# A change to a kernel

A Trainium2 kernel in Tile. Each change is traced through the code before it is run; then its result is given, and at the end why.

## The inputs

From the reference program:

~~~python
D_MODEL = 2048
BATCH = 1
SEQ = 256
DEPTH = 2
CHUNK = 64
N_A = DEPTH // 2
N_B = DEPTH - N_A
GDN_HEADS = 16
GDN_DK = 128
GDN_DV = 128
GDN_CONV = 4
GDN_QK_DIM = GDN_HEADS * GDN_DK
GDN_V_DIM = GDN_HEADS * GDN_DV
GDN_IN_DIM = 2 * GDN_QK_DIM + 2 * GDN_V_DIM + 2 * GDN_HEADS
DIFF_HEADS = 8
DIFF_DH = 128
DIFF_QK_DIM = DIFF_HEADS * 2 * DIFF_DH
DIFF_V_DIM = DIFF_HEADS * 2 * DIFF_DH
Q_BLOCK = 128
D_FF = 5632
FFN_CONV = 3
EPS = 1e-6
kernel_name = 'yoco_gdn_diffattn_convffn_trunk'
_drawn_inputs = setup_inputs
def setup_inputs(seed: int = 0) -> dict:
    key = jax.random.key(seed)
    ks = jax.random.split(key, 24)
    f32 = jnp.float32
    def dense(k, shape, fan_in):
        return jax.random.normal(k, shape, f32) * (fan_in ** -0.5)
    def gain(k, shape):
        return 1.0 + 0.02 * jax.random.normal(k, shape, f32)
    dt = jnp.exp(jax.random.uniform(ks[9], (N_A, GDN_HEADS), f32, math.log(1e-3), math.log(1e-1)))
    return {
        'x': jax.random.normal(ks[0], (BATCH, SEQ, D_MODEL), f32),
        'norm_mix_pre': gain(ks[1], (DEPTH, D_MODEL)),
        'norm_mix_post': gain(ks[2], (DEPTH, D_MODEL)),
        'norm_ffn_pre': gain(ks[3], (DEPTH, D_MODEL)),
        'norm_ffn_post': gain(ks[4], (DEPTH, D_MODEL)),
        'gdn_w_in': dense(ks[5], (N_A, D_MODEL, GDN_IN_DIM), D_MODEL),
        'gdn_conv_w': dense(ks[6], (N_A, GDN_CONV, 2 * GDN_QK_DIM + GDN_V_DIM), GDN_CONV),
        'gdn_a_log': jnp.log(jax.random.uniform(ks[7], (N_A, GDN_HEADS), f32, 1.0, 16.0)),
        'gdn_dt_bias': dt + jnp.log(-jnp.expm1(-dt)),
        'gdn_norm_w': gain(ks[8], (N_A, GDN_DV)),
        'gdn_w_out': dense(ks[10], (N_A, GDN_V_DIM, D_MODEL), GDN_V_DIM),
        'kv_norm_w': gain(ks[11], (D_MODEL,)),
        'w_kv': dense(ks[12], (D_MODEL, DIFF_QK_DIM + DIFF_V_DIM), D_MODEL),
        'diff_w_q': dense(ks[13], (N_B, D_MODEL, DIFF_QK_DIM), D_MODEL),
        'diff_lq1': 0.1 * jax.random.normal(ks[14], (N_B, DIFF_DH), f32),
        'diff_lk1': 0.1 * jax.random.normal(ks[15], (N_B, DIFF_DH), f32),
        'diff_lq2': 0.1 * jax.random.normal(ks[16], (N_B, DIFF_DH), f32),
        'diff_lk2': 0.1 * jax.random.normal(ks[17], (N_B, DIFF_DH), f32),
        'diff_subln_w': gain(ks[18], (N_B, 2 * DIFF_DH)),
        'diff_w_o': dense(ks[19], (N_B, DIFF_V_DIM, D_MODEL), DIFF_V_DIM),
        'ffn_w_up': dense(ks[20], (DEPTH, D_MODEL, 2 * D_FF), D_MODEL),
        'ffn_conv_w': dense(ks[21], (DEPTH, FFN_CONV, D_FF), FFN_CONV),
        'ffn_conv_b': 0.01 * jax.random.normal(ks[22], (DEPTH, D_FF), f32),
        'ffn_w_down': dense(ks[23], (DEPTH, D_FF, D_MODEL), D_FF),
    }
def setup_inputs(seed=0):
    import zlib
    import numpy as np
    out = dict(_drawn_inputs(seed))
    spreads = {}
    factors = {'norm_ffn_post': 3.147,
     'kv_norm_w': 13.01,
     'diff_subln_w': 41.512,
     'ffn_conv_b': 6.321,
     'diff_lq1': 2.889,
     'diff_lk1': 2.897}
    for name, (base, spread) in spreads.items():
        noise = np.random.default_rng([zlib.crc32(name.encode()), seed]).standard_normal(out[name].shape)
        drawn = base * np.exp(spread * noise) if base else spread * noise
        out[name] = __import__('jax').numpy.asarray(drawn.astype(out[name].dtype))
    for name, factor in factors.items():
        out[name] = (out[name] * factor).astype(out[name].dtype)
    return out
~~~

## The kernel

This version passes the check below.

~~~python
import math
import numpy as np
import concourse.bass as bass
import concourse.tile as tile
from concourse import mybir
F32 = mybir.dt.float32
BF16 = mybir.dt.bfloat16
F32R = mybir.dt.float32r
AF = mybir.ActivationFunctionType
ALU = mybir.AluOpType
AX = mybir.AxisListType
P = 128
D = 2048
S = 256
KD = D // P
NH = 16
DFF = 5632
NF = DFF // P
AH = 8
EPS = 1e-6
RAW, HI, LO = 4, 4, 4
LAG = 1
AHEAD = 5
FLIP = 3
WARM = 8
EARLY = 8
SIDE = 2
WP_AFTER = 7
UM_LAG, BACK_AT, MERGE_AT = 11, 31, 17
NEG = -1.0e30
LAMBDA_INIT = 0.8 - 0.6 * math.exp(-0.3)
PSUM = bass.MemoryType.PSUM
DRAM = bass.MemoryType.DRAM
def trunk(tc, a, out):
    nc = tc.nc
    with (
        tc.tile_pool(name="const", bufs=1) as cst,
        tc.tile_pool(name="stream", bufs=1) as stp,
        tc.tile_pool(name="big", bufs=15) as bigp,
        tc.tile_pool(name="res", bufs=1) as resp,
        tc.tile_pool(name="tmp", bufs=2) as tmp,
        tc.tile_pool(name="mm", bufs=4, space=PSUM) as mmp,
        tc.tile_pool(name="ax", bufs=4, space=PSUM) as axp,
        tc.tile_pool(name="scr", bufs=1, space=DRAM) as scr,
    ):
        Trunk(nc, tc, a, out, cst, stp, bigp, resp, tmp, mmp, axp, scr).run()
class Lazy:
    def __init__(self, trunk, name):
        self.trunk, self.name, self.tiles = trunk, name, {}
    def __getitem__(self, i):
        if i not in self.tiles:
            self.tiles[i] = self.trunk.q(f"{self.name}_{i}")
        return self.tiles[i]
class Split:
    def __init__(self, trunk, nk, name):
        self.trunk, self.name, self.nk, self.tiles = trunk, name, nk, {}
    def both(self, k):
        i = k // 4
        if i not in self.tiles:
            self.tiles[i] = self.trunk.q(f"{self.name}_{i}", F32R)
        b = (k % 4) * 512
        return self.tiles[i][:, b:b + 512]
    def hi(self, k):
        return self.both(k)[:, 0:256]
    def lo(self, k):
        return self.both(k)[:, 256:512]
    def lhs(self, k, tt):
        x = self.both(k)
        return x[:, tt * P:(tt + 1) * P], x[:, 256 + tt * P:256 + (tt + 1) * P]
class Trunk:
    def __init__(self, nc, tc, a, out, cst, stp, bigp, resp, tmp, mmp, axp, scr):
        self.nc, self.tc, self.a, self.out = nc, tc, a, out
        self.cst, self.stp, self.bigp, self.resp, self.tmp = cst, stp, bigp, resp, tmp
        self.mmp, self.axp, self.scr = mmp, axp, scr
        self.due, self.ahead = [], []
    def q(self, name, dtype=F32):
        return self.bigp.tile([P, 2048], dtype, tag="R", name=name)
    def qs(self, n, name, dtype=F32):
        return [self.q(f"{name}_{i}", dtype) for i in range(n)]
    def split(self, nk, name):
        return Split(self, nk, name)
    def ax(self, name):
        return self.axp.tile([P, 512], F32, tag="ax", name=name)
    def mm(self, name):
        return self.mmp.tile([P, 512], F32, tag="mm", name=name)
    def t(self, shape, name, tag, bufs=2, dtype=F32):
        return self.tmp.tile(shape, dtype, tag=tag, name=name, bufs=bufs)
    def constants(self):
        nc, cst, a = self.nc, self.cst, self.a
        self.ident = cst.tile([P, P], F32, name="ident")
        self.ones = cst.tile([P, P], F32, name="ones")
        nc.gpsimd.memset(self.ones, 1.0)
        nc.gpsimd.memset(self.ident, 0.0)
        nc.gpsimd.affine_select(
            out=self.ident, in_=self.ident, compare_op=ALU.not_equal, fill=1.0,
            base=0, pattern=[[-1, P]], channel_multiplier=1,
        )
        self.nhalf = cst.tile([P, 32], F32, name="nhalf")
        nc.gpsimd.memset(self.nhalf, -0.5)
        self.amask = cst.tile([P, S], F32, name="amask")
        nc.gpsimd.memset(self.amask, 0.0)
        nc.gpsimd.memset(self.amask[0:64, 192:256], NEG)
        def load(name, shape):
            x = cst.tile(shape, F32, name=f"c_{name}")
            nc.sync.dma_start(x, a[name])
            return x
        self.c = {
            "cols": load("cols", [P, 6, KD]),
        }
    def constants_rest(self):
        nc, cst, a = self.nc, self.cst, self.a
        def load(name, shape):
            x = cst.tile(shape, F32, name=f"c_{name}")
            nc.sync.dma_start(x, a[name])
            return x
        self.c |= {
            "gconv": load("gconv", [P, 48, 4]),
            "fconv": load("fconv", [P, 2, NF, 4]),
            "gates": load("gates", [P, 4]),
        }
        lam4 = self.t([P, 4, P], "lam4", "xx", bufs=3)
        nc.sync.dma_start(lam4, a["lams"].partition_broadcast(P))
        self.lam = cst.tile([P, 1], F32, name="lam")
        pr = self.t([P, 2, P], "lampr", "c256")
        nc.vector.tensor_tensor(pr, lam4[:, 0:4:2, :], lam4[:, 1:4:2, :], op=ALU.mult)
        sm = self.t([P, 2], "lamsm", "sm2")
        nc.vector.tensor_reduce(sm, pr, axis=AX.X, op=ALU.add)
        ex = self.t([P, 2], "lamex", "sm2")
        nc.scalar.activation(ex, sm, AF.Exp)
        nc.vector.tensor_tensor(self.lam, ex[:, 0:1], ex[:, 1:2], op=ALU.subtract)
        nc.vector.tensor_scalar(self.lam, self.lam, LAMBDA_INIT, None, op0=ALU.add)
        self.subw = cst.tile([P, 2], F32, name="subw")
        nc.vector.tensor_scalar(self.subw, self.c["gates"][:, 2:4], 1.0 - LAMBDA_INIT, None, op0=ALU.mult)
    def rsqrt(self, dst, src, scale):
        nc = self.nc
        n = dst.free_size()
        nc.gpsimd.tensor_scalar(dst, src, scale, EPS, op0=ALU.mult, op1=ALU.add)
        nc.gpsimd.tensor_tensor(dst, dst, self.nhalf[:, :n], op=ALU.pow)
    def after_halves(self, n, fn):
        self.due.append([n, fn])
    def raw(self, src, name):
        raw = self.stp.tile([P, 1024], F32, tag="raw", bufs=RAW, name=f"raw_{name}")
        if src is not None:
            self.nc.sync.dma_start(raw, src)
        return raw
    def half(self, src, name, apart=False):
        nc = self.nc
        for d in self.due:
            d[0] -= 1
            if d[0] < 0:
                d[1]()
        self.due = [d for d in self.due if d[0] >= 0]
        cut = 2 if self.ahead else 1
        raw = self.ahead.pop(0) if self.ahead else self.raw(src, name)
        if apart:
            x = self.q(f"held_{name}", F32R)
            hi, lo = x[:, 0:1024], x[:, 1024:2048]
        else:
            hi = self.stp.tile([P, 1024], F32R, tag="hi", bufs=HI, name=f"hi_{name}")
            lo = self.stp.tile([P, 1024], F32R, tag="lo", bufs=LO, name=f"lo_{name}")
        for i in range(cut):
            c = slice(i * 1024 // cut, (i + 1) * 1024 // cut)
            nc.scalar.copy(hi[:, c], raw[:, c])
            nc.vector.tensor_tensor(lo[:, c], raw[:, c], hi[:, c].bitcast(F32), op=ALU.subtract)
        return hi, lo
    def wstat(self, srcs, xT, name, early=0):
        ps = [self.mm(f"ps_{name}_{i}") for i in range(len(srcs))]
        for hf in range(2):
            parts = [self.half(src[hf], f"{name}_{i}_{hf}") for i, src in enumerate(srcs)]
            ks = range(hf * 8, hf * 8 + 8)
            self.wstat_half(ps, parts, list(range(hf * 8, hf * 8 + 8)), xT, early)
        return ps
    def wstat_half(self, ps, parts, ks, xT, early):
        nc = self.nc
        def high(k, i, tt=None):
            x, to = xT.both(k), ps[i]
            if tt is not None:
                x, to = (y.rearrange("p (a t) -> p a t", a=2)[:, :, tt * P:(tt + 1) * P] for y in (x, to))
            nc.tensor.matmul(to, parts[i][0][:, k % 8 * P:(k % 8 + 1) * P], x, start=(k == 0 and tt != 1), stop=False)
        def low(k, i):
            nc.tensor.matmul(ps[i][:, 256:512], parts[i][1][:, k % 8 * P:(k % 8 + 1) * P], xT.hi(k), start=False, stop=(k == KD - 1))
        each = [(k, i) for k in ks for i in range(len(ps))]
        ahead = [x for x in each if x[0] < early]
        for tt in range(2):
            for k, i in ahead:
                high(k, i, tt)
        for x in ahead:
            low(*x)
        rest = each[len(ahead):]
        for j in range(0, len(rest), 2):
            for x in rest[j:j + 2]:
                high(*x)
            for x in rest[j:j + 2]:
                low(*x)
    def wstats(self, srcs, xT, first, name):
        for o in self.wstat([srcs[i] for i in range(first)], xT, f"{name}_f", EARLY):
            yield o
        for i in range(first, srcs.shape[0]):
            yield self.wstat([srcs[i]], xT, f"{name}_{i}")[0]
    def add_halves(self, dst, ps, name, rows=slice(0, P), scaled=True):
        nc = self.nc
        c = self.t([P, S], f"c_{name}", "c256")
        nc.scalar.copy(c[rows], ps[rows, 256:512])
        nc.vector.tensor_tensor(dst, ps[rows, 0:256], c[rows], op=ALU.add)
        if scaled:
            nc.vector.tensor_tensor(dst, dst, self.rb[rows], op=ALU.mult)
    def xstat(self, src, nk, xT, evac, name, ahead=0):
        for nb in range(4):
            ps = [self.mm(f"ps_{name}_{nb}_{tt}") for tt in range(2)]
            n = nk // 2
            late = ahead if nb == 3 else 0
            held = []
            for kg in range(n):
                held.append((kg, self.half(src[nb, kg], f"{name}_{nb}_{kg}", apart=kg >= n - min(late, 4))))
                if kg < n - late:
                    for tt in range(2):
                        self.xstat_piece(ps[tt], xT, tt, held, nk)
                    held = []
            if not late or self.last:
                for tt in range(2):
                    self.xstat_piece(ps[tt], xT, tt, held, nk)
                    evac(nb, tt, ps[tt])
                continue
            self.xstat_piece(ps[0], xT, 0, held, nk)
            evac(nb, 0, ps[0])
            with self.tc.manual_schedule(engines={mybir.EngineType.PE}):
                self.xstat_piece(ps[1], xT, 1, held[:FLIP], nk)
                self.enter_first()
                self.xstat_piece(ps[1], xT, 1, held[FLIP:], nk)
            evac(nb, 1, ps[1])
    def xstat_piece(self, ps, xT, tt, held, nk):
        nc = self.nc
        for kg, (hi, lo) in held:
            for kk in range(2):
                k = kg * 2 + kk
                w = slice(kk * 512, (kk + 1) * 512)
                xh, xl = xT.lhs(k, tt)
                nc.tensor.matmul(ps, xh, hi[:, w], start=(k == 0), stop=False)
                nc.tensor.matmul(ps, xh, lo[:, w], start=False, stop=False)
                nc.tensor.matmul(ps, xl, hi[:, w], start=False, stop=(k == nk - 1))
    def square(self, tt, q):
        junk = self.t([P, 512], "jk", "junk", dtype=BF16)
        self.nc.scalar.activation(junk, self.h[:, tt, q * 512:(q + 1) * 512], AF.Square, accum_out=self.ssh[:, tt, q:q + 1])
    def flip(self, ps, at, k, tt):
        self.nc.tensor.transpose(ps[:, at:at + P], self.h[:, tt, k * P:(k + 1) * P], self.ident)
    def in_order(self):
        E = mybir.EngineType
        return self.tc.manual_schedule(engines={E.PE, E.DVE, E.Activation})
    def pair(self, name):
        return [self.ax(f"{name}_{i}") for i in range(2)]
    def enter_first(self):
        wi, xT, name, keep = self.entry
        with self.in_order():
            self.update(0, 0, 512)
            self.update(0, 512, 512)
            ps = self.pair(f"t0_{name}")
            for k in range(EARLY):
                self.flip(ps[k % 2], k // 2 * P, k, 0)
            for k in range(EARLY):
                self.put(xT, k, ps[k % 2][:, k // 2 * P:(k // 2 + 1) * P], wi, 0)
            if keep is not None:
                for i in range(2):
                    self.keep_half(keep, ps, i, 0)
            self.update(0, 1024, 512)
            self.update(0, 1536, 512)
    def keep_half(self, keep, ps, i, tt):
        dst = keep[0].rearrange("p (k i t) -> p k i t", i=2, t=S)[:, :, i, tt * P:(tt + 1) * P]
        self.nc.scalar.copy(dst, ps[i].rearrange("p (k t) -> p k t", t=P))
    def enter(self):
        nc = self.nc
        wi, xT, name, keep = self.entry
        split = EARLY if self.rp[0] is not None else 0
        with self.in_order():
            quads, sq = {}, list(range(8))
            def first(i):
                if i < 4 and i * 4 >= split:
                    quads[i] = self.pair(f"tr_{name}_{i}")
                    for j in range(4):
                        self.flip(quads[i][j % 2], j // 2 * S, i * 4 + j, 0)
            first(split // 4)
            self.update(1, 0, 256)
            for i in range(4):
                if i * 4 < split and i % 2 == 0:
                    ps = self.pair(f"t1_{name}_{i}")
                for e in range(2):
                    c = i * 512 + (e + 1) * 256
                    if c == 1536 and self.rp[0] is not None:
                        self.weigh(3, 1)
                    if c < D:
                        self.update(1, c, 256)
                    for j in (2 * e, 2 * e + 1):
                        k = i * 4 + j
                        if k < split:
                            self.flip(ps[k % 2], k // 2 * P, k, 1)
                        else:
                            self.flip(quads[i][j % 2], j // 2 * S + P, k, 1)
                    for j in (2 * e, 2 * e + 1):
                        k = i * 4 + j
                        if k < split:
                            self.put(xT, k, ps[k % 2][:, k // 2 * P:(k // 2 + 1) * P], wi, 1)
                        else:
                            self.put(xT, k, quads[i][j % 2][:, j // 2 * S:(j // 2 + 1) * S], wi)
                    if e == 0 and i * 4 >= split:
                        first(i + 1)
                    if split and (i >= 2 or e == 1):
                        self.square(*divmod(sq.pop(0), 4))
                if keep is not None:
                    for j in range(2):
                        if i * 4 >= split:
                            dst = keep[i // 2][:, i % 2 * 1024:(i % 2 + 1) * 1024].rearrange("p (k i t) -> p k i t", i=2, t=S)
                            nc.scalar.copy(dst[:, :, j, :], quads[i][j].rearrange("p (k t) -> p k t", t=S))
                        elif i * 4 + 4 == split:
                            self.keep_half(keep, ps, j, 1)
            for x in sq:
                self.square(*divmod(x, 4))
        self.r = self.t([P, 2], f"r_{name}", "rr")
        s1 = self.t([P, 2], f"s1_{name}", "sm1", bufs=4)
        nc.vector.tensor_reduce(s1, self.ssh, axis=AX.X, op=ALU.add)
        self.rsqrt(self.r, s1, 1.0 / D)
        pb = self.ax(f"rb_{name}")
        for tt in range(2):
            dg = self.t([P, P], f"dg_{name}{tt}", "jd")
            nc.vector.tensor_scalar(dg, self.ident, self.r[:, tt:tt + 1], None, op0=ALU.mult)
            nc.tensor.matmul(pb[:, tt * P:(tt + 1) * P], self.ones, dg, start=True, stop=True)
        self.rb = self.t([P, S], f"rb_{name}", "rb", bufs=1)
        nc.vector.tensor_copy(self.rb, pb[:, 0:256])
    def put(self, xT, k, src, wi, tt=None):
        nc = self.nc
        w = self.c["cols"][:, wi, k:k + 1]
        hi, lo = xT.hi(k), xT.lo(k)
        if tt is not None:
            hi, lo = (x[:, tt * P:(tt + 1) * P] for x in (hi, lo))
        nc.scalar.activation(hi, src, AF.Copy, scale=w)
        nc.vector.scalar_tensor_tensor(lo, src, w, hi.bitcast(F32), op0=ALU.mult, op1=ALU.subtract)
    def begin_post(self, which, name):
        self.mw = self.qs(2, f"mw_{name}")
        self.wp = self.q(f"wp_{name}")
        self.after_halves(WP_AFTER, lambda wp=self.wp: self.nc.sync.dma_start(wp, self.a["post"][which:which + 1, :].partition_broadcast(P)))
        self.ssp = self.t([P, 2, 4], f"ssp_{name}", "ss8")
    def evac_post(self, nb, tt, ps):
        nc = self.nc
        junk = self.t([P, 512], f"jp_{nb}_{tt}", "junk", dtype=BF16)
        nc.scalar.activation(junk, ps, AF.Square, accum_out=self.ssp[:, tt, nb:nb + 1])
        if nb == 3:
            s1 = self.t([P, 1], f"q1_{tt}", "sm1", bufs=4)
            nc.vector.tensor_reduce(s1, self.ssp[:, tt, :], axis=AX.X, op=ALU.add)
            self.rp[tt] = self.t([P, 1], f"qr_{tt}", "sm1b", bufs=4)
            self.rsqrt(self.rp[tt], s1, 1.0 / D)
        self.weigh = lambda nb, tt, ps=ps: nc.vector.tensor_tensor(
            self.mw[tt][:, nb * 512:(nb + 1) * 512], ps, self.wp[:, nb * 512:(nb + 1) * 512], op=ALU.mult)
        if nb < 3 or tt == 0 or self.last:
            self.weigh(nb, tt)
        if nb == 3 and tt == 0:
            self.ssh = self.t([P, 2, 4], "ssh", "ss8")
            if self.last:
                for q in range(4):
                    self.update(0, q * 512, 512)
    def update(self, tt, c, n):
        if self.rp[tt] is not None:
            sl = slice(c, c + n)
            return self.nc.vector.scalar_tensor_tensor(self.h[:, tt, sl], self.mw[tt][:, sl], self.rp[tt], self.h[:, tt, sl], op0=ALU.mult, op1=ALU.add)
    def gdn(self):
        nc, a = self.nc, self.a
        self.constants()
        self.rp = [None, None]
        self.ssh = self.t([P, 2, 4], "ssh", "ss8")
        xT = self.split(KD, "xT_in")
        first = [a["w_in"][64], a["w_in"][16], a["w_in"][0]]
        def load(q):
            sl = slice(q * 512, (q + 1) * 512)
            for tt in range(2):
                nc.sync.dma_start(self.h[:, tt, sl], a["x"][tt * P:(tt + 1) * P, sl])
        warm = self.mm("warm")
        for _ in range(WARM):
            nc.tensor.matmul(warm[:, 0:P], self.ones, self.ones, start=True, stop=True)
        self.ahead = [self.raw(None, f"first{i}") for i in range(3)]
        for i in range(2):
            load(i)
            for src, raw in zip(first, self.ahead):
                c = slice(i * 512, (i + 1) * 512)
                nc.sync.dma_start(raw[:, c], src[0][:, c])
        load(2)
        load(3)
        self.entry = (0, xT, "in", None)
        self.enter()
        self.constants_rest()
        gate, *qk = self.wstat(first, xT, "in")
        ma1 = self.qs(4, "ma1")
        ma2 = self.qs(2, "ma2")
        szt = self.qs(2, "sz")
        MA1 = [ma1[h // 4].rearrange("p (h a i) -> p h a i", h=4, a=2)[:, h % 4] for h in range(NH)]
        MA2 = [ma2[h // 8].rearrange("p (h a i) -> p h a i", h=8, a=2)[:, h % 8] for h in range(NH)]
        SZ = [szt[h // 8][:, (h % 8) * S:(h % 8 + 1) * S] for h in range(NH)]
        beta = self.gates_and_decays(gate, ma1, ma2, szt)
        g = {n: self.cst.tile([P, 2, NH], F32, name=n) for n in ("ssk", "ssq", "cc", "negc", "rbt", "rq")}
        dram = lambda n, shape: self.scr.tile(shape, F32, name=n)
        self.um, self.uc = dram("um_d", [P, 32, 32]), dram("uc_d", [P, 32])
        self.ut, self.un = dram("ut_d", [P, 32, 32]), dram("un_d", [P, 32, 32])
        late = []
        def multiply(h, kq):
            self.products(h, kq, MA1, MA2, g)
            if h % 4 == 3:
                self.after_halves(UM_LAG, lambda: self.units_out(h // 4, ma1, ma2))
        for h in range(NH):
            if h > 0:
                qk = self.wstat([a["w_in"][16 + h]], xT, f"k{h}")
            kq = self.t([P, 2, S], f"kq{h}", "xx", bufs=3)
            self.conv_silu(kq[:, 0, :], qk[0], 16 + h)
            if h > 0:
                qk.append(self.wstat([a["w_in"][h]], xT, f"q{h}")[0])
            self.conv_silu(kq[:, 1, :], qk[1], h)
            late.append((h, kq))
            if len(late) > LAG:
                multiply(*late.pop(0))
        for x in late:
            multiply(*x)
        cc, negc, rb, rq = g["cc"], g["negc"], g["rbt"], g["rq"]
        nc.vector.tensor_scalar(cc, g["ssk"], EPS, None, op0=ALU.add)
        nc.vector.reciprocal(cc, cc)
        nc.vector.tensor_tensor(cc, cc, beta, op=ALU.mult)
        nc.vector.tensor_scalar(negc, cc, -1.0, None, op0=ALU.mult)
        t128 = self.qs(2, "t128")
        T128 = [t.rearrange("p (h i) -> p h i", h=NH) for t in t128]
        units = self.q("units")
        pt = self.ax("cT_ps")
        nc.tensor.transpose(pt[0:32, 0:P], cc.rearrange("p a h -> p (a h)"), self.ident)
        cT = self.t([32, P], "cT", "jq")
        nc.vector.tensor_copy(cT, pt[0:32, 0:P])
        def scales():
            for p in range(2):
                nc.sync.dma_start(
                    self.uc[p * 64:(p + 1) * 64].rearrange("(b h) i -> h b i", b=4),
                    cT[p * NH:(p + 1) * NH].rearrange("h (b i) -> h b i", b=4))
        def eliminate():
            self.back = self.eliminate(cT, T128, units)
            fl = lambda x: x.rearrange("p a h -> p (a h)")
            self.rsqrt(fl(rb), fl(g["ssk"]), 1.0)
            nc.gpsimd.tensor_tensor(rb, rb, beta, op=ALU.mult)
            self.rsqrt(fl(rq), fl(g["ssq"]), 1.0)
            nc.gpsimd.tensor_scalar(rq, rq, P ** -0.5, None, op0=ALU.mult)
        self.after_halves(UM_LAG, scales)
        self.after_halves(UM_LAG + 2, eliminate)
        self.after_halves(BACK_AT, lambda: self.back[0]())
        self.after_halves(BACK_AT + 2, lambda: self.back[1]())
        oT = self.split(KD, "oT_gdn")
        late, heads, n = [], [], 0
        for kind, h in [("z", h) for h in range(NH)] + [("v", h) for h in range(NH)]:
            if n == MERGE_AT:
                self.merge(ma1, ma2, cc, T128, units)
            n += 1
            ps = self.wstat([a["w_in"][(48 if kind == "z" else 32) + h]], xT, f"{kind}{h}")[0]
            if kind == "z":
                s = self.t([P, S], f"zs{h}", "s256")
                self.add_halves(s, ps, f"z{h}")
                nc.scalar.activation(SZ[h], s, AF.Silu)
            else:
                vT = self.t([P, S], f"vT{h}", "vT", bufs=3)
                self.conv_silu(vT, ps, 32 + h)
                late.append((h, vT))
            while n > MERGE_AT and len(late) > 1:
                heads.append(self.head(*late.pop(0), MA1, MA2, T128, negc, rb, rq))
                if len(heads) > 1:
                    self.head_end(*heads.pop(0), SZ, oT)
        heads.append(self.head(*late.pop(0), MA1, MA2, T128, negc, rb, rq))
        for i, x in enumerate(heads):
            self.after_halves(1 + 2 * i, lambda x=x: self.head_end(*x, SZ, oT))
        self.begin_post(0, "gdn")
        self.entry = (1, self.split(KD, "xT_f0"), "f0", None)
        self.xstat(a["w_out"], KD, oT, self.evac_post, "wo", ahead=AHEAD)
    def products(self, h, kq, MA1, MA2, g):
        nc = self.nc
        m1, m2 = MA1[h], MA2[h]
        p1 = self.ax(f"p1_{h}")
        nc.tensor.matmul(p1, kq[:, 0, 0:P], kq.rearrange("p a t -> p (a t)"), start=True, stop=True)
        p2 = self.ax(f"p2_{h}")
        nc.tensor.matmul(p2[:, 0:256], kq[:, 0, P:S], kq[:, :, P:S], start=True, stop=True)
        for p in range(2):
            qt = p2[:, 256 + p * P:256 + (p + 1) * P]
            nc.tensor.transpose(qt, kq[:, 1, p * P:(p + 1) * P], self.ident)
            junk = self.t([P, P], f"jq{h}{p}", "jq")
            nc.scalar.activation(junk, qt, AF.Square, accum_out=g["ssq"][:, p, h:h + 1])
        for p, pp in ((0, p1), (1, p2)):
            junk = self.t([P, P], f"jd{h}", "jd")
            nc.vector.scalar_tensor_tensor(junk, pp[:, 0:P], 1.0, self.ident, op0=ALU.mult, op1=ALU.mult, accum_out=g["ssk"][:, p, h:h + 1])
        nc.vector.tensor_tensor(m1[:, 0, :], p1[:, 0:256], m1[:, 1, :], op=ALU.mult)
        nc.vector.tensor_tensor(m1[:, 1, :], p1[:, 256:512], m1[:, 1, :], op=ALU.mult)
        nc.vector.tensor_tensor(m2[:, 0, :], p2[:, 0:128], m2[:, 1, :], op=ALU.mult)
        nc.vector.tensor_tensor(m2[:, 1, :], p2[:, 128:256], m2[:, 1, :], op=ALU.mult)
    def conv_silu(self, dst, ps, ct):
        nc = self.nc
        s = self.t([P, S], f"s{ct}", "s256")
        self.add_halves(s, ps, f"qkv{ct}")
        w = self.c["gconv"]
        y = self.t([P, S], f"y{ct}", "y256")
        nc.scalar.activation(y, s, AF.Copy, scale=w[:, ct, 3:4])
        for j in (1, 2, 3):
            nc.vector.scalar_tensor_tensor(y[:, j:S], s[:, 0:S - j], w[:, ct, 3 - j:4 - j], y[:, j:S], op0=ALU.mult, op1=ALU.add)
        nc.scalar.activation(dst, y, AF.Silu)
    def gates_and_decays(self, ps, ma1, ma2, szt):
        nc = self.nc
        s = self.t([P, S], "ba_s", "s256")
        self.add_halves(s[0:64], ps, "ba", slice(0, 64))
        after, upto = szt[0][:, 1024:1152], szt[0][:, 1152:1280]
        nc.gpsimd.affine_select(
            out=after, in_=self.ones, compare_op=ALU.is_gt, fill=0.0,
            base=0, pattern=[[-1, P]], channel_multiplier=1,
        )
        nc.gpsimd.affine_select(
            out=upto, in_=self.ones, compare_op=ALU.is_ge, fill=0.0,
            base=0, pattern=[[1, P]], channel_multiplier=-1,
        )
        w1, w2, ee, z = (szt[0][:, i * S:(i + 1) * S] for i in range(4))
        bg = self.t([P, S], "ba_bg", "y256")
        nc.gpsimd.memset(bg, 0.0)
        B = slice(0, 16)
        nc.scalar.activation(bg[B], s[B], AF.Exp, scale=-1.0)
        nc.vector.tensor_scalar(bg[B], bg[B], 1.0, None, op0=ALU.add)
        nc.vector.reciprocal(bg[B], bg[B])
        A = slice(32, 48)
        g = self.c["gates"]
        xa = self.t([P, S], "ba_xa", "vT", bufs=3)
        nA = self.t([P, 1], "ba_nA", "sm1", bufs=4)
        nc.vector.tensor_scalar(xa[A], s[A], g[A, 0:1], None, op0=ALU.add)
        nc.vector.tensor_scalar(w1[A], xa[A], -1.0, None, op0=ALU.mult)
        nc.vector.tensor_tensor(w1[A], w1[A], xa[A], op=ALU.min)
        nc.scalar.activation(ee[A], w1[A], AF.Exp)
        nc.scalar.activation(nA[A], g[A, 1:2], AF.Exp)
        nc.vector.tensor_scalar(w1[A], ee[A], 1.0, None, op0=ALU.add)
        nc.scalar.activation(w2[A], w1[A], AF.Ln)
        nc.vector.tensor_scalar(w1[A], w1[A], -1.0, None, op0=ALU.add)
        nc.vector.tensor_scalar(z[A], w1[A], 0.0, None, op0=ALU.is_equal)
        nc.vector.tensor_tensor(w1[A], w1[A], z[A], op=ALU.add)
        nc.vector.tensor_tensor(w2[A], w2[A], z[A], op=ALU.add)
        nc.vector.reciprocal(w1[A], w1[A])
        nc.vector.tensor_tensor(w2[A], w2[A], w1[A], op=ALU.mult)
        nc.vector.tensor_tensor(w2[A], w2[A], ee[A], op=ALU.mult)
        nc.vector.scalar_tensor_tensor(w2[A], xa[A], 0.0, w2[A], op0=ALU.max, op1=ALU.add)
        nc.vector.tensor_scalar(bg[A], w2[A], nA[A], -1.0, op0=ALU.mult, op1=ALU.mult)
        pt = self.ax("bgT_ps")
        for p in range(2):
            nc.tensor.transpose(pt[:, p * 64:(p + 1) * 64], bg[0:64, p * P:(p + 1) * P], self.ident[0:64, 0:64])
        bgT = self.cst.tile([P, 2, 64], F32, name="bgT")
        nc.vector.tensor_copy(bgT, pt[:, 0:128].rearrange("p (a c) -> p a c", a=2))
        sfx = self.t([P, NH], "sfx", "sfx", bufs=1)
        for q in range(4):
            hs = slice(q * 4, (q + 1) * 4)
            gm = []
            for p in range(2):
                o = (q % 2) * 1024 + p * 512
                m = szt[1][:, o:o + 512].rearrange("p (h i) -> p h i", h=4)
                nc.vector.tensor_tensor(
                    m, upto.unsqueeze(1).to_broadcast([P, 4, P]),
                    bgT[:, p, 32 + q * 4:36 + q * 4].unsqueeze(2).to_broadcast([P, 4, P]), op=ALU.mult)
                gm.append(m)
            d1 = self.ax(f"d1_{q}")
            nc.tensor.matmul(d1, after, gm[0], start=True, stop=True)
            d2 = self.ax(f"d2_{q}")
            nc.tensor.matmul(d2, after, gm[1], start=True, stop=True)
            d3 = self.ax(f"d3_{q}")
            nc.tensor.matmul(d3, self.ones, gm[1], start=True, stop=True)
            v = lambda x: x.rearrange("p (h i) -> p h i", h=4)
            nc.vector.tensor_copy(sfx[:, hs], v(d1)[:, :, P - 1])
            m1 = ma1[q].rearrange("p (h a i) -> p h a i", h=4, a=2)[:, :, 1, :]
            m2 = ma2[q // 2].rearrange("p (h a i) -> p h a i", h=8, a=2)[:, (q % 2) * 4:(q % 2) * 4 + 4, 1, :]
            nc.scalar.activation(m1[:, :, 0:P], v(d1), AF.Exp)
            nc.scalar.activation(m2, v(d2), AF.Exp)
            for j in range(4):
                h = q * 4 + j
                nc.scalar.activation(m1[:, j, P:S], d3[:, j * P:(j + 1) * P], AF.Exp, bias=sfx[:, h:h + 1])
            for m in (m1[:, :, 0:P], m2):
                nc.gpsimd.affine_select(out=m, in_=m, compare_op=ALU.is_ge, fill=0.0, base=0, pattern=[[0, 4], [1, P]], channel_multiplier=-1)
        return bgT[:, :, 0:NH]
    def units_out(self, grp, ma1, ma2):
        for p, ms in ((0, ma1), (1, ma2)):
            n = NH // len(ms)
            m = ms[grp * 4 // n].rearrange("p (h a i) -> p h a i", h=n, a=2)
            h0 = grp * 4 % n
            for b in range(4):
                bs = slice(b * 32, (b + 1) * 32)
                u = (p * 4 + b) * NH + grp * 4
                self.nc.sync.dma_start(self.um[u:u + 4].rearrange("h j i -> j h i"), m[bs, h0:h0 + 4, 0, bs])
    def eliminate(self, cT, T128, room):
        nc, um, uc, ut, un = self.nc, self.um, self.uc, self.ut, self.un
        for t in T128:
            nc.gpsimd.memset(t, 0.0)
        m = room[:, 0:1024].rearrange("p (j i) -> p j i", j=32)
        nc.sync.dma_start(m, um)
        cu = self.t([P, 32], "uc", "uc", bufs=1)
        nc.sync.dma_start(cu, uc)
        tu = room[:, 1024:2048].rearrange("p (j i) -> p j i", j=32)
        nc.gpsimd.memset(tu, 0.0)
        nc.gpsimd.memset(tu.rearrange("p i c -> p (i c)")[:, 0:1024:33], 1.0)
        nc.gpsimd.tensor_tensor(m, m, cu.unsqueeze(1).to_broadcast([P, 32, 32]), op=ALU.mult)
        for k in range(31):
            n, w = 31 - k, k + 1
            pr = self.t([P, n, w], f"pr{k}", "junk")
            nc.gpsimd.tensor_tensor(
                pr, m[:, k, k + 1:32].unsqueeze(2).to_broadcast([P, n, w]),
                tu[:, k, 0:w].unsqueeze(1).to_broadcast([P, n, w]), op=ALU.mult)
            nc.gpsimd.tensor_tensor(tu[:, k + 1:32, 0:w], tu[:, k + 1:32, 0:w], pr, op=ALU.subtract)
        nc.gpsimd.tensor_copy(m, tu.rearrange("p i c -> p c i"))
        def there():
            nc.sync.dma_start(ut, m)
            nc.sync.dma_start(un, tu)
        def back():
            for p in range(2):
                for b in range(4):
                    u = slice((p * 4 + b) * NH, (p * 4 + b + 1) * NH)
                    bs = slice(b * 32, (b + 1) * 32)
                    nc.sync.dma_start(T128[p][bs, :, bs], ut[u].rearrange("h c i -> c h i"))
                    if b < 3:
                        o = (b * 32 + 64) % 128
                        nc.sync.dma_start(T128[p][bs, :, o:o + 32], un[u].rearrange("h i c -> i h c"))
        return there, back
    def merge(self, ma1, ma2, cc, T128, room):
        nc = self.nc
        def mt(p, h):
            ms = (ma1, ma2)[p]
            n = NH // len(ms)
            return ms[h // n].rearrange("p (h a i) -> p h a i", h=n, a=2)[:, h % n, 0, :]
        for p in range(2):
            t = T128[p]
            w1 = self.ax(f"iw{p}").rearrange("p (h i) -> p h i", h=NH)
            w2 = self.ax(f"ix{p}").rearrange("p (h i) -> p h i", h=NH)
            ws = room[:, p * 512:(p + 1) * 512].rearrange("p (h i) -> p h i", h=NH)
            A, B = (slice(0, 32), slice(64, 96)), (slice(32, 64), slice(96, 128))
            for a, b, o in ((A[0], B[0], 64), (A[1], B[1], 0)):
                for h in range(NH):
                    nc.tensor.matmul(w1[b, h, :], mt(p, h)[a, b], t[a, h, o:o + 32], start=True, stop=True)
            for b in B:
                nc.vector.tensor_tensor(ws[b], w1[b], cc[b, p, :].unsqueeze(2).to_broadcast([32, NH, 32]), op=ALU.mult)
            for a, b in zip(A, B):
                for h in range(NH):
                    nc.tensor.matmul(w2[a, h, :], ws[b, h, :], t[b, h, b], start=True, stop=True)
            for h in range(NH):
                nc.tensor.matmul(w2[B[0], h, :], t[B[0], h, B[0]], ws[B[0], h, :], start=True, stop=True)
            for a, b in zip(A, B):
                nc.vector.tensor_scalar(t[a, :, b], w2[a], -1.0, None, op0=ALU.mult)
            nc.vector.tensor_scalar(t[B[0], :, 64:96], w2[B[0]], -1.0, None, op0=ALU.mult)
            nc.gpsimd.memset(t[A[1], :, 0:32], 0.0)
        a, b = slice(0, 64), slice(64, 128)
        for p in range(2):
            t = T128[p]
            for i in range(2):
                hs = slice(i * 8, (i + 1) * 8)
                w = self.ax(f"iy{p}{i}").rearrange("p (h i) -> p h i", h=8)
                ws = room[:, 1024 + i * 512:1536 + i * 512].rearrange("p (h i) -> p h i", h=8)
                for h in range(8):
                    nc.tensor.matmul(w[b, h, :], mt(p, i * 8 + h)[a, b], t[a, i * 8 + h, b], start=True, stop=True)
                nc.vector.tensor_tensor(ws[b], w[b], cc[b, p, hs].unsqueeze(2).to_broadcast([64, 8, 64]), op=ALU.mult)
                for h in range(8):
                    nc.tensor.matmul(w[a, h, :], ws[b, h, :], t[b, i * 8 + h, b], start=True, stop=True)
                nc.vector.tensor_scalar(t[a, hs, b], w[a], -1.0, None, op0=ALU.mult)
    def head(self, h, vT, MA1, MA2, T128, negc, rb, rq):
        nc = self.nc
        px = self.ax(f"px{h}")
        c = [px[:, i * P:(i + 1) * P] for i in range(4)]
        vs = self.t([P, 2, P], f"vs{h}", "vs")
        x = self.t([P, 2, P], f"x{h}", "xx", bufs=3)
        for p in range(2):
            nc.tensor.transpose(c[p], vT[:, p * P:(p + 1) * P], self.ident)
        for p in range(2):
            nc.vector.tensor_scalar(vs[:, p, :], c[p], rb[:, p, h:h + 1], None, op0=ALU.mult)
        nc.tensor.matmul(c[2], T128[0][:, h, :], vs[:, 0, :], start=True, stop=True)
        nc.scalar.copy(x[:, 0, :], c[2])
        nc.tensor.matmul(c[3], MA1[h][:, 0, P:S], x[:, 0, :], start=True, stop=True)
        nc.vector.scalar_tensor_tensor(vs[:, 1, :], c[3], negc[:, 1, h:h + 1], vs[:, 1, :], op0=ALU.mult, op1=ALU.add)
        nc.tensor.matmul(c[2], T128[1][:, h, :], vs[:, 1, :], start=True, stop=True)
        nc.scalar.copy(x[:, 1, :], c[2])
        po = px[:, 0:S].rearrange("p (a d) -> p a d", a=2)
        nc.tensor.matmul(po[:, 0, :], MA1[h][:, 1, 0:P], x[:, 0, :], start=True, stop=True)
        nc.tensor.matmul(po[:, 1, :], MA1[h][:, 1, P:S], x[:, 0, :], start=True, stop=False)
        nc.tensor.matmul(po[:, 1, :], MA2[h][:, 1, :], x[:, 1, :], start=False, stop=True)
        ss = self.t([P, 2], f"os{h}", "os2", bufs=4)
        ro = self.t([P, 2], f"or{h}", "or2", bufs=4)
        on = self.t([P, 2, P], f"on{h}", "on")
        for p in range(2):
            nc.scalar.activation(on[:, p, :], po[:, p, :], AF.Square, scale=rq[:, p, h:h + 1], accum_out=ss[:, p:p + 1])
        self.rsqrt(ro, ss, 1.0 / P)
        nc.gpsimd.tensor_tensor(ro, ro, rq[:, :, h], op=ALU.mult)
        return h, px, po, on, ro
    def head_end(self, h, px, po, on, ro, SZ, oT):
        nc = self.nc
        for p in range(2):
            nc.vector.tensor_scalar(on[:, p, :], po[:, p, :], ro[:, p:p + 1], None, op0=ALU.mult)
        for p in range(2):
            nc.tensor.transpose(px[:, 256 + p * P:256 + (p + 1) * P], on[:, p, :], self.ident)
        of = self.t([P, S], f"of{h}", "of")
        nc.vector.scalar_tensor_tensor(of, px[:, 256:512], self.c["cols"][:, 4, 0:1], SZ[h], op0=ALU.mult, op1=ALU.mult)
        nc.scalar.copy(oT.hi(h), of)
        nc.vector.tensor_tensor(oT.lo(h), of, oT.hi(h).bitcast(F32), op=ALU.subtract)
    def ffn(self, l):
        nc, a = self.nc, self.a
        xT = self.entry[1]
        self.enter()
        w = self.c["fconv"]
        hT = self.split(NF, f"hT{l}")
        tiles = self.wstats(a[f"w_up{l}"], xT, SIDE, f"up{l}")
        for f in range(NF):
            s = self.t([P, S], f"gs{l}_{f}", "s256")
            self.add_halves(s, next(tiles), f"g{l}_{f}")
            y = self.t([P, S], f"gy{l}_{f}", "y256")
            nc.vector.tensor_scalar(y, s, w[:, l, f, 2:3], w[:, l, f, 3:4], op0=ALU.mult, op1=ALU.add)
            for j in (1, 2):
                nc.vector.scalar_tensor_tensor(y[:, j:S], s[:, 0:S - j], w[:, l, f, 2 - j:3 - j], y[:, j:S], op0=ALU.mult, op1=ALU.add)
            nc.scalar.activation(y, y, AF.Silu)
            u = self.t([P, S], f"u{l}_{f}", "vT", bufs=3)
            self.add_halves(u, next(tiles), f"u{l}_{f}")
            nc.vector.tensor_tensor(u, u, y, op=ALU.mult)
            nc.scalar.copy(hT.hi(f), u)
            nc.vector.tensor_tensor(hT.lo(f), u, hT.hi(f).bitcast(F32), op=ALU.subtract)
        self.begin_post(1 + 2 * l, f"f{l}")
        if l == 0:
            self.entry = (2, self.split(KD, "xT_q"), "at", Lazy(self, "hT_kv"))
        self.xstat(a[f"w_dn{l}"], NF, hT, self.evac_post, f"d{l}", ahead=AHEAD)
    def attention(self):
        nc, a = self.nc, self.a
        wi, xq, name, hT = self.entry
        self.enter()
        kqt = self.qs(4, "kqT")
        kq = [kqt[c // 4][:, (c % 4) * 512:(c % 4 + 1) * 512].rearrange("p (a t) -> p a t", a=2) for c in range(2 * AH)]
        for c, ps in enumerate(self.wstats(a["w_q"], xq, SIDE, "aq")):
            self.add_halves(kq[c][:, 1, :], ps, f"aq{c}")
        xkv = self.split(KD, "xT_kv")
        for k in range(KD):
            self.put(xkv, k, hT[k // 8][:, (k % 8) * S:(k % 8 + 1) * S], 5)
        at = self.qs(2, "aT")
        aT = [at[h // 4][:, (h % 4) * 384:(h % 4 + 1) * 384] for h in range(AH)]
        for c, ps in enumerate(self.wstats(a["w_k"], xkv, 1, "ak")):
            self.add_halves(kq[c][:, 0, :], ps, f"ak{c}")
            if c % 2 == 1:
                self.after_halves(2, lambda h=c // 2: self.weights_of(h, kq, aT[h]))
        vt = self.qs(2, "va")
        oT = self.split(KD, "oT_at")
        r = self.r
        def evac_v(nb, tt, ps):
            nc.vector.tensor_scalar(vt[tt][:, nb * 512:(nb + 1) * 512], ps, r[:, tt:tt + 1], None, op0=ALU.mult)
            if tt == 1:
                for h in (2 * nb, 2 * nb + 1):
                    self.attend(h, vt, aT[h], oT)
        self.xstat(a["w_v"], KD, xkv, evac_v, "av")
        self.begin_post(2, "at")
        self.entry = (3, self.split(KD, "xT_f1"), "f1", None)
        self.xstat(a["w_o"], KD, oT, self.evac_post, "ao", ahead=AHEAD)
    def weights_of(self, h, kq, aT):
        nc = self.nc
        parts = (slice(0, P), slice(P, 384))
        pm, rs = [], self.t([P, 2, 2], f"rs{h}", "rs4")
        for m in range(2):
            c = 2 * h + m
            ps = self.ax(f"sc{c}")
            nc.tensor.matmul(ps[:, 0:P], kq[c][:, 1, 0:P], kq[c][:, 0, 0:P], start=True, stop=True)
            nc.tensor.matmul(ps[:, P:384], kq[c][:, 1, P:S], kq[c][:, 0, :], start=True, stop=True)
            s = self.t([P, 384], f"sm{c}", "vs")
            for sl, mask in ((parts[0], self.amask[:, P:S]), (parts[1], self.amask)):
                nc.vector.scalar_tensor_tensor(s[:, sl], ps[:, sl], P ** -0.5, mask, op0=ALU.mult, op1=ALU.add)
            mx = self.t([P, 2], f"mx{c}", "mx2")
            pr = self.t([P, 384], f"pr{c}", "xx", bufs=3)
            for i, sl in enumerate(parts):
                nc.vector.tensor_reduce(mx[:, i:i + 1], s[:, sl], axis=AX.X, op=ALU.max, negate=True)
            for i, sl in enumerate(parts):
                nc.scalar.activation(pr[:, sl], s[:, sl], AF.Exp, bias=mx[:, i:i + 1], accum_out=rs[:, m, i:i + 1])
            pm.append(pr)
        nc.vector.reciprocal(rs, rs)
        nc.vector.tensor_scalar(rs[:, 1, :], rs[:, 1, :], self.lam, None, op0=ALU.mult)
        pt = self.ax(f"at{h}")
        for i, sl in enumerate(parts):
            nc.vector.tensor_scalar(pm[1][:, sl], pm[1][:, sl], rs[:, 1, i:i + 1], None, op0=ALU.mult)
            nc.vector.scalar_tensor_tensor(pm[0][:, sl], pm[0][:, sl], rs[:, 0, i:i + 1], pm[1][:, sl], op0=ALU.mult, op1=ALU.subtract)
        for j in range(3):
            nc.tensor.transpose(pt[:, j * P:(j + 1) * P], pm[0][:, j * P:(j + 1) * P], self.ident)
        nc.scalar.copy(aT, pt[:, 0:384])
    def attend(self, h, vt, aT, oT):
        nc = self.nc
        es = slice(h * 256, (h + 1) * 256)
        po = self.ax(f"po{h}").rearrange("p (t e) -> p t e", t=2)
        nc.tensor.matmul(po[:, 0, :], aT[:, 0:P], vt[0][:, es], start=True, stop=True)
        nc.tensor.matmul(po[:, 1, :], aT[:, P:S], vt[0][:, es], start=True, stop=False)
        nc.tensor.matmul(po[:, 1, :], aT[:, S:384], vt[1][:, es], start=False, stop=True)
        ss = self.t([P, 2], f"as{h}", "os2", bufs=4)
        ro = self.t([P, 2], f"ar{h}", "or2", bufs=4)
        on = self.t([P, 2, 256], f"aon{h}", "on")
        for tt in range(2):
            nc.scalar.activation(on[:, tt, :], po[:, tt, :], AF.Square, accum_out=ss[:, tt:tt + 1])
        self.rsqrt(ro, ss, 1.0 / 256)
        self.after_halves(3, lambda: self.attend_end(h, po, on, ro, oT))
    def attend_end(self, h, po, on, ro, oT):
        nc = self.nc
        for tt in range(2):
            nc.vector.tensor_scalar(on[:, tt, :], po[:, tt, :], ro[:, tt:tt + 1], None, op0=ALU.mult)
        pt = self.ax(f"aot{h}")
        for e in range(2):
            for tt in range(2):
                b = e * 256 + tt * P
                nc.tensor.transpose(pt[:, b:b + P], on[:, tt, e * P:(e + 1) * P], self.ident)
        for e in range(2):
            k = 2 * h + e
            w = self.subw[:, e:e + 1]
            hi, lo = oT.hi(k), oT.lo(k)
            nc.scalar.activation(hi, pt[:, e * 256:(e + 1) * 256], AF.Copy, scale=w)
            nc.vector.scalar_tensor_tensor(lo, pt[:, e * 256:(e + 1) * 256], w, hi.bitcast(F32), op0=ALU.mult, op1=ALU.subtract)
    def run(self):
        nc = self.nc
        self.last = False
        self.h = self.resp.tile([P, 2, D], F32, name="h")
        self.gdn()
        self.ffn(0)
        self.attention()
        self.last = True
        self.ffn(1)
        for tt in range(2):
            for q in range(4):
                if tt == 1:
                    self.update(1, q * 512, 512)
                sl = slice(q * 512, (q + 1) * 512)
                nc.sync.dma_start(self.out[tt * P:(tt + 1) * P, sl], self.h[:, tt, sl])
def _w_stationary(w):
    c = w.shape[1] // P
    return np.ascontiguousarray(w.reshape(2, 8, P, c, P).transpose(3, 0, 2, 1, 4)).reshape(c, 2, P, 1024)
def _x_stationary(w):
    k = w.shape[0] // 256
    return np.ascontiguousarray(w.reshape(k, 2, P, 4, 512).transpose(3, 0, 2, 1, 4)).reshape(4, k, P, 1024)
def _columns(w):
    return w.reshape(-1, P).T
def _layout(i):
    f = np.float32
    w_in = np.zeros((D, 65 * P), f)
    w_in[:, :8192] = i["gdn_w_in"][0][:, :8192]
    w_in[:, 8192:8208] = i["gdn_w_in"][0][:, 8192:8208]
    w_in[:, 8224:8240] = i["gdn_w_in"][0][:, 8208:8224]
    cols = np.zeros((P, 6, KD), f)
    for n, w in enumerate((i["norm_mix_pre"][0], i["norm_ffn_pre"][0], i["norm_mix_pre"][1], i["norm_ffn_pre"][1])):
        cols[:, n] = _columns(w)
    cols[:, 4, 0] = i["gdn_norm_w"][0]
    cols[:, 5] = _columns(i["kv_norm_w"])
    gates = np.zeros((P, 4), f)
    gates[32:48, 0] = i["gdn_dt_bias"][0]
    gates[32:48, 1] = i["gdn_a_log"][0]
    gates[:, 2:4] = _columns(i["diff_subln_w"][0])
    fconv = np.zeros((P, 2, NF, 4), f)
    for n in range(2):
        for j in range(3):
            fconv[:, n, :, j] = _columns(i["ffn_conv_w"][n, j])
        fconv[:, n, :, 3] = _columns(i["ffn_conv_b"][n])
    a = {
        "x": i["x"][0],
        "cols": cols,
        "gconv": i["gdn_conv_w"][0].reshape(4, 48, P).transpose(2, 1, 0),
        "fconv": fconv,
        "gates": gates,
        "lams": np.stack([i["diff_lq1"][0], i["diff_lk1"][0], i["diff_lq2"][0], i["diff_lk2"][0]])[None],
        "post": np.stack([i["norm_mix_post"][0], i["norm_ffn_post"][0], i["norm_mix_post"][1], i["norm_ffn_post"][1]]),
        "w_in": _w_stationary(w_in),
        "w_out": _x_stationary(i["gdn_w_out"][0]),
        "w_k": _w_stationary(i["w_kv"][:, :D]),
        "w_v": _x_stationary(i["w_kv"][:, D:]),
        "w_q": _w_stationary(i["diff_w_q"][0]),
        "w_o": _x_stationary(i["diff_w_o"][0]),
    }
    for n in range(2):
        up = i["ffn_w_up"][n].reshape(D, 2, NF, P).transpose(0, 2, 1, 3).reshape(D, 2 * DFF)
        a[f"w_up{n}"] = _w_stationary(up)
        a[f"w_dn{n}"] = _x_stationary(i["ffn_w_down"][n])
    return {k: np.ascontiguousarray(v) for k, v in a.items()}
def build(arrays):
    import concourse.bacc as bacc
    nc = bacc.Bacc("TRN2", target_bir_lowering=False, num_devices=1, dynamic_dma_scratch_size=1024)
    aps = {
        n: nc.dram_tensor(f"in_{n}", v.shape, mybir.dt.from_np(v.dtype), kind="ExternalInput").ap()
        for n, v in arrays.items()
    }
    out = nc.dram_tensor("out_0", (S, D), F32, kind="ExternalOutput").ap()
    with tile.TileContext(nc, schedule_with_timeline_sim=True) as tc, tc.manual_schedule(engines={mybir.EngineType.SP}):
        trunk(tc, aps, out)
    return nc
def kernel(**inputs):
    from concourse.bass_utils import run_bass_kernel_spmd
    arrays = _layout({n: np.asarray(v) for n, v in inputs.items()})
    nc = build(arrays)
    r = run_bass_kernel_spmd(nc, [{f"in_{n}": v for n, v in arrays.items()}], core_ids=[0])
    return r.results[0]["out_0"].reshape(1, S, D)
~~~

## The check

Each version is built for the chip and then run in the instruction-level simulator with its race detector on. The run must end, and the outputs must be finite and agree with the reference within bounds. A version can fail by a data race, a semaphore race, a deadlock, NaN or inf, wrong values, a read of memory that it has not written, or a refusal by the build. The simulator fills memory that was never written with NaN and refuses most reads of bytes that still belong to an earlier tile. Tile gives a tile its slot at its first write; tiles of one tag take their slots in the order in which the code first writes them, while other ready work may be reordered; a deadlock over slots is found when the kernel is built.

## Change 1, to the kernel above

~~~diff
--- before.py
+++ after.py
@@ -500,11 +500,7 @@
         nc = self.nc
         s = self.t([P, S], "ba_s", "s256")
         self.add_halves(s[0:64], ps, "ba", slice(0, 64))
-        after, upto = szt[0][:, 1024:1152], szt[0][:, 1152:1280]
-        nc.gpsimd.affine_select(
-            out=after, in_=self.ones, compare_op=ALU.is_gt, fill=0.0,
-            base=0, pattern=[[-1, P]], channel_multiplier=1,
-        )
+        upto = szt[0][:, 1152:1280]
         nc.gpsimd.affine_select(
             out=upto, in_=self.ones, compare_op=ALU.is_ge, fill=0.0,
             base=0, pattern=[[1, P]], channel_multiplier=-1,
@@ -541,32 +537,32 @@
             nc.tensor.transpose(pt[:, p * 64:(p + 1) * 64], bg[0:64, p * P:(p + 1) * P], self.ident[0:64, 0:64])
         bgT = self.cst.tile([P, 2, 64], F32, name="bgT")
         nc.vector.tensor_copy(bgT, pt[:, 0:128].rearrange("p (a c) -> p a c", a=2))
-        sfx = self.t([P, NH], "sfx", "sfx", bufs=1)
+        gs = [bgT[:, p, 32:64] for p in range(2)]
+        row = self.ax("G_row")
+        col = self.ax("G_col")
+        nc.tensor.matmul(row[0:32, 0:P], gs[0], upto, start=True, stop=True)
+        nc.tensor.matmul(row[0:32, P:S], gs[0], self.ones, start=True, stop=False)
+        nc.tensor.matmul(row[0:32, P:S], gs[1], upto, start=False, stop=True)
+        nc.tensor.matmul(col[:, 0:32], upto, gs[0], start=True, stop=True)
+        nc.tensor.matmul(col[:, 32:64], self.ones, gs[0], start=True, stop=False)
+        nc.tensor.matmul(col[:, 32:64], upto, gs[1], start=False, stop=True)
+        rowS = self.t([32, S], "G_rowS", "c256")
+        nc.vector.tensor_copy(rowS, row[0:32, 0:S])
+        nG = self.t([P, 64], "nG", "sfx", bufs=1)
+        nc.vector.tensor_scalar(nG, col[:, 0:64], -1.0, None, op0=ALU.mult)
+        gd = self.scr.tile([1, NH * S], F32, name="G_d")
+        nc.gpsimd.dma_start(gd.rearrange("o (h i) -> (o h) i", h=NH), rowS[0:NH])
         for q in range(4):
-            hs = slice(q * 4, (q + 1) * 4)
-            gm = []
-            for p in range(2):
-                o = (q % 2) * 1024 + p * 512
-                m = szt[1][:, o:o + 512].rearrange("p (h i) -> p h i", h=4)
-                nc.vector.tensor_tensor(
-                    m, upto.unsqueeze(1).to_broadcast([P, 4, P]),
-                    bgT[:, p, 32 + q * 4:36 + q * 4].unsqueeze(2).to_broadcast([P, 4, P]), op=ALU.mult)
-                gm.append(m)
-            d1 = self.ax(f"d1_{q}")
-            nc.tensor.matmul(d1, after, gm[0], start=True, stop=True)
-            d2 = self.ax(f"d2_{q}")
-            nc.tensor.matmul(d2, after, gm[1], start=True, stop=True)
-            d3 = self.ax(f"d3_{q}")
-            nc.tensor.matmul(d3, self.ones, gm[1], start=True, stop=True)
-            v = lambda x: x.rearrange("p (h i) -> p h i", h=4)
-            nc.vector.tensor_copy(sfx[:, hs], v(d1)[:, :, P - 1])
+            G = szt[q // 2][:, (q % 2) * 1024:(q % 2 + 1) * 1024]
+            nc.gpsimd.dma_start(G, gd[0:1, q * 1024:(q + 1) * 1024].partition_broadcast(P))
+        for q in range(4):
+            G = szt[q // 2][:, (q % 2) * 1024:(q % 2 + 1) * 1024].rearrange("p (h i) -> p h i", h=4)
             m1 = ma1[q].rearrange("p (h a i) -> p h a i", h=4, a=2)[:, :, 1, :]
             m2 = ma2[q // 2].rearrange("p (h a i) -> p h a i", h=8, a=2)[:, (q % 2) * 4:(q % 2) * 4 + 4, 1, :]
-            nc.scalar.activation(m1[:, :, 0:P], v(d1), AF.Exp)
-            nc.scalar.activation(m2, v(d2), AF.Exp)
             for j in range(4):
                 h = q * 4 + j
-                nc.scalar.activation(m1[:, j, P:S], d3[:, j * P:(j + 1) * P], AF.Exp, bias=sfx[:, h:h + 1])
+                nc.scalar.activation(m1[:, j, :], G[:, j, :], AF.Exp, bias=nG[:, h:h + 1])
+                nc.scalar.activation(m2[:, j, :], G[:, j, P:S], AF.Exp, bias=nG[:, 32 + h:33 + h])
             for m in (m1[:, :, 0:P], m2):
                 nc.gpsimd.affine_select(out=m, in_=m, compare_op=ALU.is_ge, fill=0.0, base=0, pattern=[[0, 4], [1, P]], channel_multiplier=-1)
         return bgT[:, :, 0:NH]
~~~

### Trace

1. The diff, in order.
 - Hunk 1 drops `after` and its `affine_select`; `upto` stays at `szt[0][:, 1152:1280]`.
 - Hunk 2a adds `gs`, two "ax" PSUM tiles `G_row` and `G_col`, and six matmuls.
 - Hunk 2b adds `rowS` (tag "c256", [32,256]) and `nG` (tag "sfx", bufs 1, now [P,64]).
 - Hunk 2c adds DRAM tile `G_d` [1,4096], one store and four broadcast loads on the gpsimd queue into `szt`.
 - Hunk 2d drops `gm`, `d1`, `d2`, `d3` and `sfx`. Exp now reads `G` with bias `nG`, four heads times two per q. The final `affine_select` is unchanged.

2. Are the prefix sums right? `upto[t,i]` is 1 where i - t >= 0. `row[0:32, 0:P]` = sum over t of g[t,h]·upto[t,i] = G_i for i = 0..127. `row[0:32, P:S]` adds the whole first half (`self.ones`) and the second-half prefix. `col[:, 0:32]` gives G_j with j on partitions, and `col[:, 32:64]` gives G_{128+j}. `gs` takes columns 32:64. Head h sits at 32+h, and columns 48:64 are zero from `memset(bg, 0.0)`. The layout agrees with `nG[:, h]` and `nG[:, 32+h]`.

3. Do the accumulation flags destroy anything? In `row`, the start on P:S clears written bits of the bank, not data, as the Trainium skill's PSUM page states. Columns 0:P are already complete, and the next matmul into P:S finds its own bits set. `col` follows the same sequence. Outputs are 256 and 64 fp32 columns, within a bank of 512. "ax" has four slots, and `bgT_ps`, `G_row`, `G_col` use three of them. No group loses its sum.

4. Are all bytes written before being read? `rowS` takes [0:32, 0:256], fully produced by matmuls. `nG` takes all 64 produced columns. The store sends 16 rows of 256, which is 4096 elements, all of `G_d`. For q=0 the load reads 0:1024 into `szt[0][:, 0:1024]`; q=1 reads 1024:2048 into `szt[0][:, 1024:2048]`; q=3 reads 3072:4096 into `szt[1][:, 1024:2048]`. Head h=5 is q=1, j=1: source offset 1024+256 = 5·256. Head 15 is q=3, j=3: 3072+768 = 15·256. Indices close.

5. Can the q=1 load overwrite `upto` while matmuls read it? Both are accesses to one tile, `szt[0]`, so the load depends on the reading matmuls. The data chain orders it too for the row matmuls: the load needs `G_d`, which needs `rowS`, which needs `row`. The two `col` matmuls using `upto` rely on the tile's tracked overlap. The loads over `w1`, `w2`, `ee`, `z` at 0:1024 come after bgT, which consumed them. The store and loads share DRAM tile `G_d`, whose write-to-read dependency is tracked; the DMA page requires a completion wait, and the tile is allocated from `scr`, as `um_d` is. No race is visible.

6. Does the gpsimd queue have room with `dynamic_dma_scratch_size=1024`? These are the first DMAs on that queue in this kernel. By the swizzle description, a 128-partition transfer needs about 9 descriptors per side per engine. Rings over 16 partitions of 1024 B hold 16384/16 = 1024 descriptors, or 64 per engine if divided evenly; four loads total 36. How the simulator divides it is not printed. No overflow shows. Dtypes match on both ends, and SWDGE is legal here.

7. SBUF space, since it is tight. big 122880 + stream 49152 + res 16384 = 188416. tmp: xx 6144, c256/s256/y256 6144, vT 3072, junk 2048, jd/jq/rb 3072, vs 3072, on 4096, of 2048, uc 128, sfx 256, small tags 832 = 30912. const is about 6112. The total is 225440 against a little under 229376 - 1024 = 228352. The growth of 192 bytes fits, with about 2,700 left.

8. Are the exponents the same as before? Old: `after` (t > j) times `upto` (t <= i) sums g over j < t <= i. For i < j that sum is empty, so Exp saw 0 and gave 1 before masking. New: Exp sees G_i - G_j. For i >= j it is the same sum. For i < j it is minus the sum over i < t <= j. As g is negative (`nA` times -1 times softplus), that is positive. The quantity grows with distance.

9. How large does it get? The a-projection has unit scale after the norm. `gdn_a_log` gives A in 1..16; dt is log-uniform in 0.001..0.1. With unit spread on the input, softplus averages roughly 1.5·dt. At i=0, j=127 the exponent is about 127·1.5·A·dt. It passes 88, fp32 overflow, when A·dt exceeds about 0.46. For A=16 that needs dt > 0.029, about a quarter of draws; for A=8, dt > 0.058, about one in eight. Over 16 heads at least one such head is likely, near nine in ten. At i=127, j=0 the exponent is negative and harmless. The same holds in `m2` within the second half. Exp then writes +inf into the masked corner of `m1` or `m2`.

10. Does the mask remove it? `affine_select` with fill 0.0 selects rather than multiplies, so the final decays would be zero there and `products` would see finite numbers. But the inf is written by the activation and read by the select, so it exists on the way. The removed `after` matrix was what kept every exponent at or below zero.

11. Does cancellation hurt? G may reach several hundred at i=255, with fp32 spacing about 3e-5 to 6e-5, so retained decays are off by roughly 1e-4 relative in the fast heads only. That is mild.

12. Weighing: layout, ordering, space and flags close. The unmasked triangle's Exp overflow is not schedule dependent, only draw dependent, and is expected for a fast-decaying head. Forecast: inf on the way at the new activations into `m1` and `m2`; a pass remains possible if the draw stays below 88 or the intermediate inf goes unexamined.

Verdict before the run: it produces NaN or inf (chance of passing: 30 in 100).

### Result

The version produced NaN or inf.

~~~text
NonfiniteError: dt.float32@sz_0_391_set+1024:[[2048, 128], [1, 256]]_acted has 2631 nonfinite elements, 8.0291748046875%
~~~

## Trying a fix

Step 9 found this. `sz_0` at offset 1024 with 256 columns is the `G` row of q=1, j=0, head 4, the input of the Exp into `m1`. 2631 of 128·256 = 32768 results overflowed, which is the printed 8.029 percent. The exponent needs a ceiling of zero before Exp.

~~~diff
--- before.py
+++ after.py
@@ -562,6 +562,8 @@
             for j in range(4):
                 h = q * 4 + j
-                nc.scalar.activation(m1[:, j, :], G[:, j, :], AF.Exp, bias=nG[:, h:h + 1])
-                nc.scalar.activation(m2[:, j, :], G[:, j, P:S], AF.Exp, bias=nG[:, 32 + h:33 + h])
+                nc.vector.tensor_scalar(m1[:, j, :], G[:, j, :], nG[:, h:h + 1], 0.0, op0=ALU.add, op1=ALU.min)
+                nc.vector.tensor_scalar(m2[:, j, :], G[:, j, P:S], nG[:, 32 + h:33 + h], 0.0, op0=ALU.add, op1=ALU.min)
+                nc.scalar.activation(m1[:, j, :], m1[:, j, :], AF.Exp)
+                nc.scalar.activation(m2[:, j, :], m2[:, j, :], AF.Exp)
             for m in (m1[:, :, 0:P], m2):
                 nc.gpsimd.affine_select(out=m, in_=m, compare_op=ALU.is_ge, fill=0.0, base=0, pattern=[[0, 4], [1, P]], channel_multiplier=-1)
~~~

Kept entries have i >= j, where the sum of negative gates is at most zero, so `min` leaves them alone apart from rounding. Masked entries now give Exp at most 1 before `affine_select` zeroes them. The sums land in `m1` and `m2`, so no tile is added. Remaining risks are the rounding of differences of large prefix sums and an ordering fault in the broadcast loads that the early stop hid; both look small. Chance of passing: 82 in 100.

The patched version passed the check.

The run confirms the cap: with every exponent held at zero or below, no activation overflowed and the outputs agreed with the reference; on a chip it was not run. The patch cures the overflow at both activations and keeps the prefix sums and broadcast loads. It gives up the fused bias add, at the price of 32 VectorE instructions. The ordering fault that the forecast allowed for did not appear.

## Why change 1 failed

The rule comes from the message: a nonfinite activation result is refused at once, whatever a later instruction does with it. Before the change, `after` times `upto` was empty for i < j, so the exponent there was 0. By the code, `affine_select` with `fill=0.0` replaces exactly that triangle before `products` reads it. A chip would therefore likely be unharmed (not run).

The trace in hindsight. Steps 8 to 10 decided it and hold: the sign for i < j, the size needed, and the inf that exists before the select. Recounted: 88/(127·1.5) = 0.46; 0.029 and 0.058 leave about 27% and 12% of log-uniform draws; over 16 heads that gives about 0.88. Step 7's total of 225440 and margin of about 2,700 hold.

The first result settles two doubts: this draw has a fast enough head, and the check does examine the intermediate. Step 6 rested on a guess about how the rings divide. The patched version keeps that store and those four broadcast loads, so under the simulator they were accepted. It also keeps the differences of step 11, whose rounding stayed within the bounds.

To carry over. When a directly summed decay is replaced by a difference of prefix sums, work out the sign and size of the exponent in the triangle that is masked only after Exp. This checker refuses the inf there even though the later select would discard it.
